# A change to a kernel

A Trainium2 kernel in raw Bass. Each change is traced through the code before it is run; then its result is given, and at the end why.

## The inputs

From the reference program:

~~~python
D_MODEL = 1024
BATCH = 1
SEQ = 512
DEPTH = 2
PLE_DIM = 256
ROPE_THETA = 500000.0
MAX_POS_OFFSET = 4096
A_HEAD_DIM = 64
A_HEADS = D_MODEL // (2 * A_HEAD_DIM)
A_ROT = A_HEAD_DIM // 4
A_PATTERNS = ((128, 1), (512, 4), (2048, 16))
B_HEADS = D_MODEL // 128
B_Q_LORA = 3 * D_MODEL // 8
B_KV_LORA = D_MODEL // 4
B_NOPE = 64
B_ROPE = 32
B_V = 64
C_HEAD_DIM = 64
C_HEADS = D_MODEL // (2 * C_HEAD_DIM)
C_ROT = C_HEAD_DIM // 4
D_FF = 256 * math.ceil(8 * D_MODEL / 3 / 256)
CONV_WIDTH = 3
Q_BLOCK = 128
LN_EPS = 1e-5
RMS_EPS = 1e-6
NEG_INF = -1e30
N_AB = (DEPTH + 1) // 2
N_C = DEPTH // 2
ALPHA = (2 * DEPTH) ** 0.25
BETA = (8 * DEPTH) ** -0.25
A_WIDTH = A_HEADS * A_HEAD_DIM
AB_IN = 3 * A_WIDTH + B_Q_LORA + B_KV_LORA + B_ROPE
AB_MIX = A_WIDTH + B_HEADS * B_V
C_QK = C_HEADS * 2 * C_HEAD_DIM
C_MIX = C_HEADS * 2 * C_HEAD_DIM
N_BRANCH = 4
BRANCH_WIDTH = D_MODEL // N_BRANCH
HEAD_DIM = 64
NSA_HEADS = BRANCH_WIDTH // HEAD_DIM
NSA_CMP_LEN = 32
def setup_inputs(seed=0):
    out = dict(first_inputs(seed))
    for name, value in second_inputs(seed + 1).items():
        if name != "x":
            out[name + "_2"] = value
    return out
def setup_inputs(seed=0):
    import zlib
    import numpy as np
    out = dict(_drawn_inputs(seed))
    spreads = {}
    factors = {'ab_q_norm': 8.0,
     'ab_kv_norm': 8.0,
     'c_subln': 8.0,
     'ffn_conv_b': 7.645,
     'cmp_pos_2': 5.358,
     'cmp_b1_2': 21.996,
     'cmp_b2_2': 8.0}
    for name, (base, spread) in spreads.items():
        noise = np.random.default_rng([zlib.crc32(name.encode()), seed]).standard_normal(out[name].shape)
        drawn = base * np.exp(spread * noise) if base else spread * noise
        out[name] = __import__('jax').numpy.asarray(drawn.astype(out[name].dtype))
    for name, factor in factors.items():
        out[name] = (out[name] * factor).astype(out[name].dtype)
    return out
~~~

## The kernel

This version passes the check below. Parts that the changes do not touch are left out, as marked.

~~~python
import math
from contextlib import ExitStack
import numpy as np
import concourse.bass as bass
from concourse import mybir
F32 = mybir.dt.float32
F32R = mybir.dt.float32r
BF16 = mybir.dt.bfloat16
I32 = mybir.dt.int32
ALU = mybir.AluOpType
ACT = mybir.ActivationFunctionType
AX_X = mybir.AxisListType.X
P = 128
S = 512
D = 1024
KD = D // P
ST = S // P
DEPTH = 2
HD = 64
A_HEADS = 8
B_HEADS, B_NOPE, B_ROPE, B_QK = 8, 64, 32, 96
Q_LORA, KV_LORA = 384, 256
C_HEADS = 8
FF = 256 * math.ceil(8 * D / 3 / 256)
KF = FF // P
PLE = 256
LN_EPS, RMS_EPS = 1e-5, 1e-6
ALPHA = (2 * DEPTH) ** 0.25
LAMBDA_INIT = 0.8 - 0.6 * math.exp(-0.3)
ROPE_THETA, MASK = 500000.0, -1e30
N_BRANCH, BW = 4, 256
CMP_N, CMP_LEN, CMP_STRIDE = 32, 32, 16
PAD = 16
RING = 2
BLK = 1024
KB = 256
class Tally:
    def __init__(self, keys=()):
        self.value = {}
        for key in keys:
            self.add(key)
    def add(self, key):
        assert key not in self.value, key
        self.value[key] = len(self.value) + 1
    def __getitem__(self, key):
        return self.value[key]
# ... lines 47 to 51 left out
    for layer in range(DEPTH):
# ... lines 53 to 60 left out
    for layer in range(DEPTH):
# ... lines 62 to 70 left out
BLOCKS = block_plan()
AT = {key: n for n, key in enumerate(BLOCKS)}
# ... lines 73 to 104 left out
    for n, key in enumerate(BLOCKS):
        kind, at = key[0], key[1:]
# ... lines 107 to 132 left out
        elif kind in ("gate", "up"):
# ... lines 134 to 193 left out
    bias = np.zeros((P, DEPTH), np.float32)
# ... lines 195 to 204 left out
        col = np.zeros(P, np.float32)
        for lo in range(0, P, width):
# ... lines 207 to 217 left out
def table_pack():
# ... lines 219 to 232 left out
    for lo in range(0, P, B_ROPE):
# ... lines 234 to 242 left out
    half = HD // 8
    inv = np.float32(ROPE_THETA) ** (-np.arange(half, dtype=np.float32) / np.float32(half))
    full = np.zeros(P, np.float32)
    for lo in (0, HD):
# ... lines 247 to 259 left out
    bias = np.where(seen, 0.0, MASK).astype(np.float32).reshape(ST, P, 1, CMP_N)
# ... lines 261 to 290 left out
    for layer in range(DEPTH):
# ... lines 292 to 296 left out
UNITS = attention_units()
# ... lines 298 to 304 left out
    for layer in range(DEPTH):
# ... lines 306 to 308 left out
ROPES_1 = len(ROPES) - 5 * DEPTH
ROPE_AT = {key: n for n, key in enumerate(ROPES)}
N_INPUTS, N_LATER = 5, 4
N_CLEAR = 9
# ... lines 313 to 319 stand in the diff
def build(nc, dram, out):
    ctx = ExitStack()
    with ctx:
        def sb(name, shape, dt=F32):
            return ctx.enter_context(nc.sbuf_tensor(name, shape, dt))
        def sem(name):
            return ctx.enter_context(nc.semaphore(name))
        REGION = 134
        ring = sb("ring", [P, RING, BLK])
        w_parts = [sb("w_hi", [P, RING, BLK], F32R), sb("w_lo", [P, RING, BLK], F32R)]
# ... lines 330 to 341 left out
        std = sb("std", [P, 2, S])
        rstd = sb("rstd", [P, 2, S])
        early_sum = rope_tmp[:, 0, :]
# ... lines 345 to 355 left out
        banks = ctx.enter_context(nc.psum_tensor("bank", [P, 8, S], F32))
        psum = [banks[:, i, :] for i in range(8)]
        def place(kb, *shape):
            at, n = int(kb * KB), int(np.prod(shape))
            assert at + n <= REGION * KB
            v = region[:, at:at + n]
            if len(shape) == 2:
                return v.rearrange("p (a b) -> p a b", a=shape[0])
            if len(shape) == 3:
                return v.rearrange("p (a b c) -> p a b c", a=shape[0], b=shape[1])
            if len(shape) == 4:
                return v.rearrange("p (a b c d) -> p a b c d", a=shape[0], b=shape[1], c=shape[2])
            return v
        def parts(name, kb, *shape, base=region_at):
# ... lines 370 to 375 left out
        def col(name, i=0, rows=slice(0, P)):
            return cols[rows, COLS[name] + i:COLS[name] + i + 1]
# ... lines 378 to 383 left out
        ident, ones = tab("ident", P), tab("ones", P)
        perm_a, perm_b = tab("perm_a", P), tab("perm_b", P)
        inv_count = tab("inv_count", 2 * S).rearrange("p (t s) -> p t s", t=2)
        moving = parts("moving", 0, KD, S)
# ... lines 388 to 407 left out
        v_c = place(96, ST, KD * P)
        square = place(64, KD, S)
        hid_kb = 2 * KF
        hid = parts("hid", 32, KF, S)
# ... lines 412 to 417 stand in the diff
        rope_parts = parts("rope", 0, 2, S, base=prob_at)
        sig_p = place(96, KD, S)
        kcvc = prob[:, 0, :]
        blocks_x = prob[:, 1:3, :].rearrange("p t (l n) -> p (t l) n", n=CMP_N)
# ... lines 422 to 448 left out
        full = [sem(f"slot{i}_full") for i in range(RING)]
        split_hi, split_ready = sem("split_hi"), sem("split_ready")
        hi_ready, parts_ready = sem("hi_ready"), sem("parts_ready")
        x_in = [sem(f"x_in{i}") for i in range(KD // 2)]
        hid_hi, hid_parts = sem("hid_hi"), sem("hid_parts")
        later_in, late_in, unit_set = sem("later_in"), sem("late_in"), sem("unit_set")
        half_done, block_done = sem("half_done"), sem("block_done")
        inputs_in = sem("inputs_in")
        setup_dve, setup_act = sem("setup_dve"), sem("setup_act")
        link_dve, link_act = sem("link_dve"), sem("link_act")
        v_stored = sem("v_stored")
        rope_raw, rope_split, rope_perm, roped = sem("rope_raw"), sem("rope_split"), sem("rope_perm"), sem("roped")
        lat_raw, qb_stored, kb_stored = sem("lat_raw"), sem("qb_stored"), sem("kb_stored")
        squared, summed, std_ready, normed = sem("squared"), sem("summed"), sem("std_ready"), sem("normed")
        scored, maxed, exped, scaled = sem("scored"), sem("maxed"), sem("exped"), sem("scaled")
# ... lines 464 to 469 stand in the diff
        p_loaded, ple_sig, ple_term, x_ple = sem("p_loaded"), sem("ple_sig"), sem("ple_term"), sem("x_ple")
        kpe_spread = sem("kpe_spread")
        inverted, p0_scaled = sem("inverted"), sem("p0_scaled")
        c_inverse, c_spread = sem("c_inverse"), sem("c_spread")
        constants_bf = sem("constants_bf")
        stored, prepared, spread = sem("stored"), sem("prepared"), sem("spread")
        compress_step, cleared, gated = sem("compress_step"), sem("cleared"), sem("gated")
        sig_ready, merged, merge_link, x_next = sem("sig_ready"), sem("merged"), sem("merge_link"), sem("x_next")
        out_stored = sem("out_stored")
        T = {}
        T["v"] = Tally([("A", i) for i in range(4)] + [("B", i) for i in range(4)] + [("C", i) for i in range(8)])
        T["squared"], T["summed"], T["std"], T["normed"] = Tally(), Tally(), Tally(), Tally()
        for n in range(5):
            T["squared"].add(("lat", n))
        for j in range(2):
            T["summed"].add(("lat", j)), T["std"].add(("lat", j))
        for n in range(5):
            T["normed"].add(("lat", n))
        def plan_ln(i):
# ... lines 489 to 494 stand in the diff
        for g in range(2):
            T["summed"].add(("C", g)), T["std"].add(("C", g))
        plan_ln(2), plan_ln(3)
        for i in range(DEPTH + 1):
            for n in range(KD):
                T["squared"].add(("rms", i, n)), T["normed"].add(("rms", i, n))
            T["summed"].add(("rms", i)), T["std"].add(("rms", i))
        T["parts"] = Tally([("x", 0, n) for n in range(KD)] + [("lat", n) for n in range(5)])
        for layer in range(DEPTH):
# ... lines 504 to 508 left out
        for layer in range(DEPTH):
# ... lines 510 to 514 left out
        for layer in range(DEPTH):
            for key in ["gsig", "fl", "ln", "gcol", "vs", "vw", "fq0", "fq1", "fk0", "fk1", "hidk", "hidv", "pool0", "pool1", "cmp_exp", "fv0", "fv1",
                        "fv2", "fv3", "cx0", "cx1", "cb0", "cb1",
                        "pm0", "pm1", "pm2", "pm3", *[f"sr{t}" for t in range(8)], *[f"sg{t}" for t in GATE_ORDER]]:
                T["stored"].add((key, layer))
            for key in ["kcvc", "small", "kskw", "vsvw", "blocks", "hid", "vc", "decay", "cmp_shift", "cmp_p", "cmp_pt", "pooled",
                        "cu0", "cu1", "convy0", "convy1"]:
                T["prepared"].add((key, layer))
# ... lines 523 to 528 stand in the diff
        def done(key):
            return AT[key] + 1
        def both(parts, at):
            return parts[0][at], parts[1][at]
        @block.sync
        def _(sp):
            for s in range(RING):
# ... lines 536 to 542 left out
            with sp.Fori(1, len(BLOCKS) // RING) as it:
                for s in range(RING):
                    sp.wait_ge(split_ready, 2 * RING * it + 2 * (s - RING + 1))
                    sp.dma_start(ring[:, s, :], dram["weights"][RING * it + s]).then_inc(full[s], 16)
            for n in range(len(BLOCKS) // RING * RING, len(BLOCKS)):
                sp.wait_ge(split_ready, 2 * (n - RING + 1))
                sp.dma_start(ring[:, n % RING, :], dram["weights"][n]).then_inc(full[n % RING], 16)
            for n in range(KD):
                sp.wait_ge(normed, T["normed"][("rms", DEPTH, n)])
# ... lines 552 to 554 left out
        def _(pe):
            def half_of(n, h):
                pe.wait_ge(split_ready, 2 * n + (h + 1))
# ... lines 558 to 560 left out
            def passes(bank, lhs, rhs, start, stop):
                pe.matmul(bank, lhs[0], rhs[0], start=start, stop=False, skip_group_check=True)
                pe.matmul(bank, lhs[0], rhs[1], start=False, stop=False, skip_group_check=True)
                return pe.matmul(bank, lhs[1], rhs[0], start=False, stop=stop, skip_group_check=True)
            def cols_of(pair, lo, n):
                return pair[0][:, lo:lo + n], pair[1][:, lo:lo + n]
            def project(key, bank, rhs, ready=None):
                w = arrived(key)
                for k in range(KD):
                    if k == KD // 2:
                        mm.then_inc(half_done, 1)
                        arrived(key, 1)
                    if ready:
                        pe.wait_ge(parts_ready, T["parts"][ready + (k,)])
                    mm = passes(bank, cols_of(w, k * P, P), rhs(k), k == 0, k == KD - 1)
# ... lines 576 to 581 stand in the diff
                    k, p = divmod(j, 3)
                    if j == 12:
                        mm.then_inc(half_done, 1)
                        arrived(key, 1)
                    mm = pe.matmul(bank, cols_of(w, k * P, P)[p == 2], moved(k)[p == 1], start=(j == 0), stop=(j == 23),
                                   skip_group_check=True)
                if part == 2:
                    mm.then_inc(block_done, 1)
            def turn_pairs(job, matrix, rows, raw, n=S):
# ... lines 591 to 594 left out
                bank = psum[4 + g % 2][0:rows, 0:n]
                if g >= ROPES_1:
                    pe.matmul(bank, matrix[0:rows, 0:rows], raw, start=True, stop=True).then_inc(rope_perm, 1)
# ... lines 598 to 601 left out
                pe.matmul(bank, lhs, rope_parts[1][0:rows, g % 2, :], start=False, stop=True).then_inc(rope_perm, 1)
# ... lines 603 to 629 left out
            def heads_in_pairs(units, q, k, v, extra, causal=False, seed=None, between=None):
                turns = [(u, i) for u in units for i in range(ST)]
                halves = [(u, h) for u in units for h in range(2)]
                def values(u, h, tiles):
                    g = GROUP_AT[u]
                    opens = not seed or u[0] == "fox"
                    last = 2 * h + 1 if causal else ST - 1
# ... lines 637 to 676 left out
            def heads_blended(units, q, k, v):
                turns = [(u, i) for u in units for i in range(ST)]
                def values(u, t):
# ... lines 680 to 683 left out
                    mm = pe.matmul(psum[6 + g % 2], v(u, t), pt[:, g % 2, t, :], start=(t == 0), stop=(t == ST - 1),
                                   skip_group_check=True)
# ... lines 686 to 689 left out
                for n, (u, i) in enumerate(turns):
# ... lines 691 to 695 left out
                    for kt in range(ST):
                        mm = pe.transpose(psum[4 + t % 2][:, kt * P:kt * P + P], blend_slot(t, 0)[:, kt * P:kt * P + P], ident)
                    mm.then_inc(turned, 1)
                    if n >= ST:
# ... lines 700 to 718 stand in the diff
                    mm = pe.matmul(bank[:], ones, tile(n), start=(n == 0), stop=(n == count - 1))
                mm.then_inc(summed, 1)
            def mixer_out(i):
                layer = i // 2
                for n in range(KD):
# ... lines 724 to 747 stand in the diff
                    def down(b, it, first=False, last=False):
                        half_of(4 * it + (d0 + b), 0)
                        w = both(w_parts, np.s_[:, (d0 + b) % RING, :])
                        if h == 0:
                            pe.wait_ge(hid_parts, 8 * it + (2 * b + 2 + KF * layer))
                        for j in range(2):
                            if j:
                                mm.then_inc(half_done, 1)
                                half_of(4 * it + (d0 + b), 1)
                            tile = both(hid, np.s_[:, 8 * it + (2 * b + j), :])
# ... lines 758 to 768 stand in the diff
            def project_p(layer, half):
                key = ("pleproj", layer, half)
                w = arrived(key)
                for k in range(2):
                    if k:
                        mm.then_inc(half_done, 1)
                        arrived(key, 1)
                    for n in range(4):
                        mm = passes(psum[4 + n][:], cols_of(w, k * S + n * P, P), both(p_parts, np.s_[:, k, :]), k == 0, k == 1)
                mm.then_inc(block_done, 1)
            def per_layer(layer):
# ... lines 780 to 794 stand in the diff
                for t in range(8):
                    if t < 4:
                        pe.wait_ge(v_stored, T["v"][("A", t)])
                    else:
                        pe.wait_ge(rope_raw, ROPE_AT[("qkA", t - 4)] + 1)
                    project(("qkA", t), psum[t % 4][:], moved)
# ... lines 801 to 854 left out
            def heads_ab(kind):
# ... lines 856 to 864 left out
                half = lambda c: slice(HD * c, HD * c + HD)
# ... lines 866 to 1113 left out
        def _(act):
            linked = [0]
            def link(ins):
                linked[0] += 1
                ins.then_inc(link_act, 1)
                act.wait_ge(link_act, linked[0])
# ... lines 1120 to 1137 left out
            def deviation(key, bank, count, eps, buf):
                act.wait_ge(summed, T["summed"][key])
                act.activation(std[:, buf, :], bank[:], ACT.Sqrt, bias=eps, scale=1.0 / count).then_inc(std_ready, 1)
            def attention(units, causal=False, masked=False, between=None):
# ... lines 1142 to 1149 left out
                for n, (u, i) in enumerate(turns):
                    t = TURN_AT[(u, i)]
                    w = (i + 1) * P if causal else S
                    for c in range(2):
# ... lines 1154 to 1157 left out
                        act.activation(p, p if masked else psum[2 * (t % 2) + c][:, 0:w], ACT.Exp, bias=negmax[:, at:at + 1],
                                       scale=-1.0 if masked else 1.0, accum_out=rowsum[:, at:at + 1]).then_inc(exped, 1)
# ... lines 1160 to 1220 left out
            def mixer_a():
# ... lines 1222 to 1231 left out
                for n in range(5):
                    act.activation(lat_square[:, n, :], lat[:, n, :], ACT.Square).then_inc(squared, 1)
                deviation(("lat", 0), psum[6], Q_LORA, col("eps_rms"), 0)
                deviation(("lat", 1), psum[7], KV_LORA, col("eps_rms"), 1)
            def mixer_b():
                act.wait_ge(block_done, done(("qup", 0)))
                for r in range(2):
                    raw(("qB", r), q_rope[:, r, :], psum[r][:], B_QK ** -0.5)
                for h in range(B_HEADS):
                    act.wait_ge(block_done, done(("qup", 1 + h // 4)))
                    bank = psum[2 + h // 2 if h < 4 else 4 + h // 2]
                    act.activation(q_b[0:B_NOPE, h, :], bank[HD * (h % 2):HD * (h % 2) + HD, :], ACT.Copy,
                                   scale=B_QK ** -0.5).then_inc(qb_stored, 1)
                act.wait_ge(block_done, done(("kvk", 0)))
                for h in range(B_HEADS):
                    act.activation(k_b[0:B_NOPE, h, :], psum[h // 2][HD * (h % 2):HD * (h % 2) + HD, :],
                                   ACT.Copy).then_inc(kb_stored, 1)
                values(range(4), ("kvv", 0), lambda i: v_ab[:, i, :], lambda i: psum[4 + i])
            def split_mix(layer, last, tiles):
                act.wait_ge(block_done, done(last))
# ... lines 1252 to 1267 stand in the diff
                n0 = AT[("gate", layer, 0)]
                act.wait_ge(p_loaded, 16 * (layer + 1))
                upper(("p", layer), p_parts[0][:, :, :], p_in_t)
                with act.Fori(0, KF // 2) as it:
                    for par in range(2):
                        w1 = COLS["conv_w"] + layer * 3 * KF + KF + par
                        b = COLS["conv_b"] + layer * KF + par
                        act.wait_ge(block_done, 4 * it + (n0 + 2 * par + 1))
                        act.activation(conv_t[:, par, :], psum[par][:], ACT.Identity,
                                       scale=cols[:, bass.ds(2 * it + w1, 1)],
                                       bias=cols[:, bass.ds(2 * it + b, 1)]).then_inc(conv_mid, 1)
                        act.wait_ge(conv_done, 2 * it + (par + 1 + KF * layer))
                        act.activation(gelu_t[:, par, :], conv_t[:, par, :], ACT.Gelu_apprx_tanh).then_inc(gelu_done, 1)
                        act.wait_ge(hid_ready, 2 * it + (par + 3 + KF * layer))
                        act.activation(hid[0][:, 2 * it + par, :], gelu_t[:, par, :], ACT.Copy).then_inc(hid_hi, 1)
            def per_layer(layer):
                for n in range(KD):
                    act.wait_ge(block_done, done(("plegate", layer, n)))
# ... lines 1286 to 1315 left out
            def gain(i, n):
# ... lines 1317 to 1320 left out
                if i < DEPTH:
                    act.activation(gained[0][:, n, :], x[:, n, :], ACT.Copy,
                                   scale=col("norm2_g", KD * i + n)).then_inc(hi_ready, 1)
# ... lines 1324 to 1333 left out
            def project_second(layer):
# ... lines 1335 to 1346 left out
                for c in range(2):
                    rows = slice(HD * c, HD * c + HD)
                    ins = act.activation(blocks[rows, :, 0, c, :], blocks_x[rows], ACT.Copy)
# ... lines 1350 to 1424 left out
        def _(dve):
            linked = [0]
            def link(ins):
                linked[0] += 1
                ins.then_inc(link_dve, 1)
                dve.wait_ge(link_dve, linked[0])
# ... lines 1431 to 1446 left out
            def inverse(dst, src, rows):
                link(dve.transpose(dst, src))
                few = inverse_tmp[rows, :]
                link(dve.reciprocal(few, dst.rearrange("p (b r) -> p b r", r=32)[:, :, 0]))
                link(dve.transpose(dst, few.unsqueeze(2).broadcast_to([rows.stop - rows.start, S // 32, 32])))
            def normalize(key, tiles, gains, buf, behind=None, first=None, bank=None):
                dve.wait_ge(std_ready, T["std"][key])
                inverse(rstd[:, buf, :], std[:, buf, :], slice(0, P))
                by = rstd[:, buf, :] if bank is None else bank
                if first:
                    first()
                for n, (dst, src) in enumerate(tiles):
                    if bank is not None and n >= 3:
                        dve.wait_ge(parts_ready, T["parts"][("h2", key[1], n - 3)])
                    dve.scalar_tensor_tensor(out=dst, in0=src, scalar=gains(n), in1=by, op0=ALU.mult,
                                             op1=ALU.mult).then_inc(normed, 1)
                    if behind and n >= 2:
                        behind(n - 2)
                for n in range(max(len(tiles) - 2, 0) if behind else len(tiles), len(tiles)):
                    behind(n)
# ... lines 1467 to 1563 left out
            def mixed_steps():
                def split(n):
                    dve.wait_ge(block_done, done(("kvv", 0)))
                    dve.wait_ge(attended, GROUP_AT[("A" if n < 4 else "B", n % 4)] + 1)
                    split_here(("mix", 0, n), n, mix[:, n, :])
                return [(0 if n < 4 else ST * (n - 3) + 4, lambda n=n: split(n)) for n in range(KD)]
            def latent_steps():
                steps = []
                for j, (name, lo, hi) in enumerate((("q_norm", 0, 3), ("kv_norm", 3, 5))):
                    def scale(j=j, name=name, lo=lo, hi=hi):
# ... lines 1574 to 1576 left out
                for n in range(5):
                    def split(n=n):
                        if n == 0:
                            dve.wait_ge(block_done, done(("kpe", 0)))
                            dve.wait_ge(normed, T["normed"][("lat", 4)])
                        split_here(("lat", n), n, lat[:, n, :])
# ... lines 1583 to 1593 left out
            def heads_ab(kind):
                if kind == "A":
                    dve.wait_ge(later_in, 16 * N_LATER)
                attention([u for u in UNITS if u[0] == kind], lambda u: mix[:, (0 if u[0] == "A" else 4) + u[1], :],
                          masked=kind == "A", first=latent_steps() if kind == "A" else mixed_steps())
            def add_early(tiles, n, early, summed_all):
                ins = dve.tensor_tensor(early_sum, tiles[:, 0, :] if n == 1 else early_sum, tiles[:, n, :], ALU.add)
                if n == early - 1:
# ... lines 1602 to 1637 stand in the diff
                    dve.tensor_tensor(x[:, n, :], hi.bitcast(F32), lo.bitcast(F32), ALU.add)
            def feed_forward(i):
                layer = i // 2
                n0 = AT[("gate", layer, 0)]
                w = COLS["conv_w"] + layer * 3 * KF
                lower(("p", layer), both(p_parts, np.s_[:, :, :]), p_in_t)
                with dve.Fori(0, KF // 2) as it:
                    for par in range(2):
# ... lines 1646 to 1656 left out
                        dve.wait_ge(block_done, 4 * it + (n0 + 2 * par + 2))
                        dve.tensor_tensor(gelu_t[:, par, :], gelu_t[:, par, :], psum[2 + par][:],
                                          ALU.mult).then_inc(hid_ready, 1)
# ... lines 1660 to 1681 left out
            def heads_c():
# ... lines 1683 to 1705 left out
                last = len(turns) - 1
# ... lines 1707 to 1709 left out
                for g in range(2):
# ... lines 1711 to 1713 left out
                    ins = dve.transpose(rstd[:, g, :], inverse_tmp[:, :].unsqueeze(2).broadcast_to([P, S // 32, 32]))
# ... lines 1715 to 1723 left out
            def lower_gained(i, n):
                hi, lo = both(gained, np.s_[:, n, :])
# ... lines 1726 to 1872 left out
            def heads_second(layer):
                def gate(u, c, i):
# ... lines 1875 to 1877 left out
                attention([u for u in UNITS if len(u) == 3 and u[1] == layer],
                          lambda u: mix[:, (6 if u[0] == "fox" else 0) + u[2], :], causal=True, gate=gate,
                          first=convolution_steps(layer))
            def merge(layer):
# ... lines 1882 to 1888 left out
                n0 = AT[("merge", layer, 0, 0)]
                with dve.Fori(0, KD // 4) as it:
                    for d in range(4):
# ... lines 1892 to 1894 left out
                        for i in range(N_BRANCH):
                            ins = dve.tensor_tensor(t[:, i, :], t[:, i, :], psum[4 + i][:], ALU.mult)
                        ins.then_inc(merge_link, 1)
                        dve.wait_ge(merge_link, 16 * it + (4 * d + 1 + 32 * layer))
                        ins = dve.tensor_tensor(t[:, 0:2, :], t[:, 0:2, :], t[:, 2:4, :], ALU.add)
                        ins.then_inc(merge_link, 1)
                        dve.wait_ge(merge_link, 16 * it + (4 * d + 2 + 32 * layer))
                        ins = dve.tensor_tensor(t[:, 0, :], t[:, 0, :], t[:, 1, :], ALU.add)
                        ins.then_inc(merge_link, 1)
                        dve.wait_ge(merge_link, 16 * it + (4 * d + 3 + 32 * layer))
                        hi, lo = both(acc, np.s_[:, 4 * it + d, :])
# ... lines 1906 to 1930 left out
        def _(pool):
            pool.memset(unit[:, :], 1.0).then_inc(unit_set, 1)
            pool.wait_ge(unit_set, 1)
            def split(s, n, used=None):
                pool.wait_ge(full[s], 16 * (n // RING) + 16 if isinstance(n, int) else used[0])
                for h, spent in enumerate((half_done, block_done)):
                    at = slice(h * BLK // 2, (h + 1) * BLK // 2)
                    if used:
                        pool.wait_ge(spent, used[1])
                    pool.tensor_tensor(w_parts[0][:, s, at], ring[:, s, at], unit[:, 0:1].broadcast_to([P, BLK // 2]),
                                       ALU.mult).then_inc(split_hi, 1)
                    pool.wait_ge(split_hi, 2 * n + (h + 1))
                    pool.tensor_tensor(w_parts[1][:, s, at], ring[:, s, at], w_parts[0][:, s, at].bitcast(F32),
                                       ALU.subtract).then_inc(split_ready, 1)
            def split_blocks(lo, hi):
                with pool.Fori(lo // RING, hi // RING) as it:
                    for s in range(RING):
                        split(s, RING * it + s, (16 * it + 16, RING * it + (s - RING + 1)))
            def scale_first(units):
                turns = [(u, i) for u in units for i in range(ST)]
                for n, turn in enumerate(turns):
                    t = TURN_AT[turn]
                    at = 2 * (t % 4)
# ... lines 1954 to 1971 stand in the diff
    nc = bacc.Bacc("TRN2", target_bir_lowering=False, num_devices=1)
    arrays = host_layout({k: np.asarray(v) for k, v in inputs.items()})
    dram = {name: nc.dram_tensor("in_" + name, a.shape, mybir.dt.from_np(a.dtype), kind="ExternalInput").ap()
            for name, a in arrays.items()}
# ... lines 1976 to 1978 left out
    return np.ascontiguousarray(got.transpose(2, 1, 0).reshape(1, S, D))
~~~

## The check

Each version is built for the chip and then run in the instruction-level simulator with its race detector on. The run must end, and the outputs must be finite and agree with the reference within bounds. A version can fail by a data race, a semaphore race, a deadlock, NaN or inf, wrong values, a read of memory that it has not written, or a refusal by the build. The simulator fills memory that was never written with NaN and refuses most reads of bytes that still belong to an earlier tile.

## Change 1, to the kernel above

~~~diff
--- before.py
+++ after.py
@@ -313,7 +313,8 @@
 SETUP = {"rest": 8, "lam_sums": 10, "all": 13}
 _c2 = round((2 * math.pi - 6.28125) * 2 ** 21) / 2 ** 21
 TWO_PI = (6.28125, _c2, 2 * math.pi - 6.28125 - _c2)
-EARLY, EARLY_DOWN = 6, 4
+EARLY = 4
+CENTRED = 4
 EARLY_RMS = (7, 7, 7)
 AHEAD = 2
 GATE_ORDER = (2, 3, 4, 5, 0, 1, 6, 7)
@@ -412,6 +413,8 @@
         conv_t = place(32 + 2 * hid_kb, 2, S)
         gelu_t = place(36 + 2 * hid_kb, 2, S)
         z_ffn = place(16, KD, S)
+        square_sum, late_sum, drift, drift_sq = (place(120 + 2 * j, S) for j in range(4))
+        square_late = place(0, 4, S)
         gained = parts("gained", 80, KD, S)
         p_in_t = place(40 + 2 * hid_kb, 2, S)
         p_parts = parts("p", 0, 2, S, base=prob_at)
@@ -464,6 +467,9 @@
         turned, pt_stored, weighed, attended = sem("turned"), sem("pt_stored"), sem("weighed"), sem("attended")
         z_ready, mean_ready, centered = sem("z_ready"), sem("mean_ready"), sem("centered")
         z_summed, squares_summed = sem("z_summed"), sem("squares_summed")
+        shift_ready, shifted, prescaled, down_out = sem("shift_ready"), sem("shifted"), sem("prescaled"), sem("down_out")
+        square_added, late_summed, variance = sem("square_added"), sem("late_summed"), sem("variance")
+        drift_squared, drift_ready, recentered = sem("drift_squared"), sem("drift_ready"), sem("recentered")
         conv_mid, conv_done, gelu_done, hid_ready = (sem("conv_mid"), sem("conv_done"), sem("gelu_done"),
                                                      sem("hid_ready"))
         conv_mid2 = sem("conv_mid2")
@@ -489,6 +495,15 @@
             for n in range(KD):
                 T["squared"].add(("ln", i, n)), T["normed"].add(("ln", i, n))
             T["summed"].add(("ln", i)), T["std"].add(("ln", i))
+            for n in range(1, KD if i % 2 else KD - 1):
+                T["square_added"].add((i, n))
+            for n in range(direct(i)):
+                T["shifted"].add((i, n))
+            for n in range(direct(i), KD):
+                T["prescaled"].add((i, n))
+        def direct(i):
+            return 4 if i % 2 else 5
+        T["square_added"], T["shifted"], T["prescaled"] = Tally(), Tally(), Tally()
         plan_ln(0), plan_ln(1)
         for n in range(C_HEADS):
             T["squared"].add(("C", n)), T["normed"].add(("C", n))
@@ -523,6 +538,8 @@
         first_c = TURN_AT[("C", 0), 0]
         def blend_slot(t, c):
             return work[:, 2 * (t % 3) + c, :]
+        def scaled_bank(i, n):
+            return psum[(4, 6, 2, 3)[2 * (i % 2) + n % 2]][:]
         def out_bank(u):
             return psum[6] if len(u) == 3 else psum[6 + GROUP_AT[u] % 2]
         block = ctx.enter_context(nc.Block())
@@ -576,6 +593,21 @@
                 mm.then_inc(block_done, 1)
             def moved(k):
                 return both(moving, np.s_[:, k, :])
+            def project_pair(first, two_banks, ready):
+                w = [both(w_parts, np.s_[:, (first + h) % RING, :]) for h in range(2)]
+                for h in range(2):
+                    half_of(first + h, 0)
+                for k in range(KD):
+                    if k == KD // 2:
+                        for h in range(2):
+                            half_of(first + h, 1)
+                    pe.wait_ge(parts_ready, T["parts"][ready + (k,)])
+                    for h in range(2):
+                        mm = passes(two_banks[h], cols_of(w[h], k * P, P), moved(k), k == 0, k == KD - 1)
+                        if k == KD - 3:
+                            mm.then_inc(half_done, 1)
+                        if k == KD - 1:
+                            mm.then_inc(block_done, 1)
             def project_third(key, bank, part):
                 w = arrived(key)
                 for j in range(8 * part, 8 * part + 8):
@@ -700,19 +732,26 @@
                         values(turns[n - ST][0], i)
                 for i in range(ST):
                     values(units[-1], i)
-            def add_mean(i, tile, first=False, last=False):
-                return pe.matmul(psum[6][:], ones, tile, start=first, stop=last, skip_group_check=True)
-            def add_early_mean(i):
+            def shift_of(i):
                 pe.wait_ge(z_summed, i + 1)
-                add_mean(i, early_sum, first=True)
+                pe.matmul(psum[6][:], ones, early_sum, start=True, stop=True).then_inc(shift_ready, 1)
             def residual_norm(i):
+                pe.wait_ge(square_added, T["square_added"][(i, 3 if i % 2 else 6)])
                 if i % 2 == 0:
-                    add_early_mean(i)
-                for n in range(EARLY_DOWN if i % 2 else EARLY, KD):
+                    pe.wait_ge(late_summed, i // 2 + 1)
+                    pe.matmul(psum[5][:], ones, late_sum, start=True, stop=False, skip_group_check=True)
+                for n in range(4 if i % 2 else KD - 1, KD):
                     pe.wait_ge(z_ready, KD * i + n + 1)
-                    mm = add_mean(i, (z_ffn if i % 2 else z)[:, n, :], last=(n == KD - 1))
+                    mm = pe.matmul(psum[5][:], ones, (z_ffn if i % 2 else z)[:, n, :], start=(i % 2 == 1 and n == 4),
+                                   stop=(n == KD - 1), skip_group_check=True)
                 mm.then_inc(mean_ready, 1)
-                sum_squares(("ln", i), psum[7], KD, lambda n: square[:, n, :])
+                if i % 2:
+                    pe.wait_ge(square_added, T["square_added"][(i, KD - 1)])
+                mm = pe.matmul(psum[7][:], ones, square_sum, start=True, stop=(i % 2 == 1), skip_group_check=True)
+                if i % 2 == 0:
+                    pe.wait_ge(squared, T["squared"][("ln", i, KD - 1)])
+                    mm = pe.matmul(psum[7][:], ones, square_late[:, 3, :], start=False, stop=True, skip_group_check=True)
+                mm.then_inc(summed, 1)
             def sum_squares(key, bank, count, tile, names=None):
                 for n in range(count):
                     pe.wait_ge(squared, T["squared"][names(n) if names else key + (n,)])
@@ -724,24 +763,29 @@
                     if n >= 4:
                         pe.wait_ge(z_ready, KD * i + n - 3)
                     project(("mixout", layer, n), psum[n % 4][:], moved, ready=("mix", layer) if n == 0 else None)
+                    if n == 4:
+                        shift_of(i)
             def feed_forward(i):
                 layer = i // 2
                 n0 = AT[("gate", layer, 0)]
-                with pe.Fori(0, KF // 2) as it:
+                pe.wait_ge(hid_ready, KF * layer + 1)
+                project_pair(n0, (psum[0][:], psum[2][:]), ("ln", i - 1))
+                def gate_and_up(it, par):
+                    pe.wait_ge(hid_ready, 2 * it + (par + 1 + KF * layer))
+                    for half in range(2):
+                        b = n0 + 2 * par + half
+                        half_of(4 * it + b, 0)
+                        w = both(w_parts, np.s_[:, b % RING, :])
+                        for k in range(KD):
+                            if k == KD // 2:
+                                mm.then_inc(half_done, 1)
+                                half_of(4 * it + b, 1)
+                            mm = passes(psum[2 * half + par][:], cols_of(w, k * P, P), moved(k), k == 0, k == KD - 1)
+                        mm.then_inc(block_done, 1)
+                gate_and_up(0, 1)
+                with pe.Fori(1, KF // 2) as it:
                     for par in range(2):
-                        pe.wait_ge(hid_ready, 2 * it + (par + 1 + KF * layer))
-                        for half in range(2):
-                            b = n0 + 2 * par + half
-                            half_of(4 * it + b, 0)
-                            w = both(w_parts, np.s_[:, b % RING, :])
-                            for k in range(KD):
-                                if k == KD // 2:
-                                    mm.then_inc(half_done, 1)
-                                    half_of(4 * it + b, 1)
-                                if par == half == 0:
-                                    pe.wait_ge(parts_ready, T["parts"][("ln", i - 1, k)])
-                                mm = passes(psum[2 * half + par][:], cols_of(w, k * P, P), moved(k), k == 0, k == KD - 1)
-                            mm.then_inc(block_done, 1)
+                        gate_and_up(it, par)
                 for h in range(2):
                     banks = psum[4:8] if h == 0 else psum[0:4]
                     d0 = AT[("down", layer, h, 0)]
@@ -758,11 +802,13 @@
                             for n in range(4):
                                 mm = passes(banks[n][:], cols_of(w, j * S + n * P, P), tile, first and j == 0,
                                             last and j == 1)
+                                if h == 1 and b == 6 and j == 1 and n < 3:
+                                    mm.then_inc(down_out, 1)
                         mm.then_inc(block_done, 1)
                     for b in range(3):
                         down(b, 0, first=(b == 0))
                     if h == 1:
-                        add_early_mean(i)
+                        shift_of(i)
                     with pe.Fori(0, 2) as it:
                         for b in range(3, 7):
                             down(b, it)
@@ -780,15 +826,17 @@
                 for n in range(KD):
                     if n == 0:
                         pe.wait_ge(parts_ready, T["parts"][("p", layer)])
-                        pe.wait_ge(std_ready, T["std"][("ln", 2 * layer + 1)])
+                        pe.wait_ge(centered, CENTRED * (2 * layer + 2))
+                        pe.wait_ge(drift_ready, 2 * layer + 2)
                         project_p(layer, 0)
+                        project_pair(AT[("plegate", layer, 0)], (psum[0][:], psum[1][:]), ("ln", 2 * layer + 1))
                     if n == 5:
                         pe.wait_ge(x_ple, KD * layer + 4)
                         project_p(layer, 1)
                     if n >= 4:
                         pe.wait_ge(ple_sig, KD * layer + n - 3)
-                    project(("plegate", layer, n), psum[n % 4][:], moved,
-                            ready=("ln", 2 * layer + 1) if n == 0 else None)
+                    if n >= 2:
+                        project(("plegate", layer, n), psum[n % 4][:], moved)
             def mixer_a():
                 tokens_values([("vA", i) for i in range(4)], moved, [psum[i][:] for i in range(4)], S, 2, ready=("x", 0))
                 pe.wait_ge(inputs_in, 16 * N_INPUTS)
@@ -1252,16 +1300,39 @@
                 for n in tiles:
                     act.wait_ge(normed, T["normed"][("C", n)])
                     upper(("mix", layer, n), moving[0][:, n, :], mix[:, n, :])
+            def scaled_ahead(i):
+                tiles = z_ffn if i % 2 else z
+                act.wait_ge(block_done, done(("down", i // 2, 0, 0) if i % 2 else ("mixout", i // 2, 0)))
+                for n in range(direct(i), KD):
+                    act.activation(tiles[:, n, :], x[:, n, :], ACT.Copy, scale=ALPHA).then_inc(prescaled, 1)
             def norm_squares(i):
                 src = z_ffn if i % 2 else z
+                scaled_ahead(i)
+                through_bank = range(1, 4 if i % 2 else KD - 1)
                 for n in range(KD):
-                    act.wait_ge(centered, KD * i + n + 1)
-                    act.activation(square[:, n, :], src[:, n, :], ACT.Square).then_inc(squared, 1)
-                deviation(("ln", i), psum[7], D, col("eps_ln"), 0)
+                    if n < direct(i):
+                        act.wait_ge(shifted, T["shifted"][(i, n)])
+                    else:
+                        act.wait_ge(z_ready, KD * i + n + 1)
+                    if n == 0:
+                        dst = square_sum
+                    elif n in through_bank:
+                        if n >= 3:
+                            act.wait_ge(square_added, T["square_added"][(i, n - 2)])
+                        dst = psum[4 + n % 2][:]
+                    else:
+                        dst = square_late[:, n - 4, :]
+                    act.activation(dst, src[:, n, :], ACT.Square).then_inc(squared, 1)
+                act.wait_ge(mean_ready, i + 1)
+                act.activation(drift, psum[5][:], ACT.Copy, scale=1.0 / D).then_inc(drift_ready, 1)
+                act.wait_ge(drift_ready, i + 1)
+                act.activation(drift_sq, drift, ACT.Square).then_inc(drift_squared, 1)
+                act.wait_ge(variance, i + 1)
+                act.activation(std[:, 0, :], std[:, 1, :], ACT.Sqrt, bias=col("eps_ln")).then_inc(std_ready, 1)
                 name = ("ln_mix_b", "ln_ffn_b")[i % 2]
                 for n in range(KD):
                     act.wait_ge(normed, T["normed"][("ln", i, n)])
-                    act.activation(moving[0][:, n, :], src[:, n, :], ACT.Identity,
+                    act.activation(moving[0][:, n, :], scaled_bank(i, n), ACT.Identity,
                                    bias=col(name, KD * (i // 2) + n)).then_inc(hi_ready, 1)
             def feed_forward(i):
                 layer = i // 2
@@ -1602,36 +1673,103 @@
                     ins.then_inc(summed_all, 1)
                 else:
                     link(ins)
+            def shift(i, n):
+                tiles = z_ffn if i % 2 else z
+                return dve.scalar_tensor_tensor(out=tiles[:, n, :], in0=psum[6][:], scalar=-1.0 / (EARLY * P),
+                                                in1=tiles[:, n, :], op0=ALU.mult, op1=ALU.add)
+            def add_squares(i, n):
+                dve.wait_ge(squared, T["squared"][("ln", i, n)])
+                if n > 1:
+                    dve.wait_ge(square_added, T["square_added"][(i, n - 1)])
+                src = square_late[:, n - 4, :] if i % 2 and n >= 4 else psum[4 + n % 2][:]
+                dve.tensor_tensor(square_sum, src, square_sum, ALU.add).then_inc(square_added, 1)
             def residual(i):
                 layer = i // 2
-                for n in range(KD):
+                tiles = z_ffn if i % 2 else z
+                def bank_of(n):
                     if i % 2 == 0:
                         dve.wait_ge(block_done, done(("mixout", layer, n)))
-                        bank = psum[n % 4]
+                        return psum[n % 4][:]
+                    if n < 4:
+                        dve.wait_ge(block_done, done(("down", layer, 0, KF // 2 - 1)))
+                        return psum[4 + n][:]
+                    if n < KD - 1:
+                        dve.wait_ge(down_out, 6 * layer + n)
                     else:
-                        dve.wait_ge(block_done, done(("down", layer, n // 4, KF // 2 - 1)))
-                        bank = psum[4 + n] if n < 4 else psum[n - 4]
-                    tiles = z_ffn if i % 2 else z
-                    dve.scalar_tensor_tensor(out=tiles[:, n, :], in0=x[:, n, :], scalar=ALPHA, in1=bank[:],
+                        dve.wait_ge(block_done, done(("down", layer, 1, KF // 2 - 1)))
+                    return psum[n - 4][:]
+                def add_product(n):
+                    dve.tensor_tensor(tiles[:, n, :], bank_of(n), tiles[:, n, :], ALU.add).then_inc(z_ready, 1)
+                for n in range(direct(i)):
+                    dve.scalar_tensor_tensor(out=tiles[:, n, :], in0=x[:, n, :], scalar=ALPHA, in1=bank_of(n),
                                              op0=ALU.mult, op1=ALU.add).then_inc(z_ready, 1)
-                    early = EARLY_DOWN if i % 2 else EARLY
-                    if 0 < n < early:
+                    if 0 < n < EARLY:
                         dve.wait_ge(z_ready, KD * i + n + 1)
-                        add_early(tiles, n, early, z_summed)
+                        add_early(tiles, n, EARLY, z_summed)
+                dve.wait_ge(shift_ready, i + 1)
+                dve.wait_ge(z_ready, KD * i + direct(i))
+                for n in range(direct(i)):
+                    shift(i, n).then_inc(shifted, 1)
+                for n in range(direct(i), KD):
+                    dve.wait_ge(prescaled, T["prescaled"][(i, n)])
+                    ins = shift(i, n)
+                link(ins)
+                if i % 2:
+                    for n in range(1, 4):
+                        add_squares(i, n)
+                    for n in range(4, KD):
+                        add_product(n)
+                    for n in range(4, KD):
+                        add_squares(i, n)
+                    return
+                add_squares(i, 1)
+                add_squares(i, 2)
+                add_product(5)
+                add_squares(i, 3)
+                dve.wait_ge(z_ready, KD * i + 6)
+                link(dve.tensor_tensor(late_sum, z[:, 4, :], z[:, 5, :], ALU.add))
+                add_squares(i, 4)
+                add_squares(i, 5)
+                add_product(6)
+                dve.wait_ge(z_ready, KD * i + 7)
+                dve.tensor_tensor(late_sum, late_sum, z[:, 6, :], ALU.add).then_inc(late_summed, 1)
+                add_squares(i, 6)
+                add_product(7)
             def norm(i):
                 t = z_ffn if i % 2 else z
-                dve.wait_ge(mean_ready, i + 1)
-                for n in range(KD):
-                    dve.scalar_tensor_tensor(out=t[:, n, :], in0=psum[6][:], scalar=-1.0 / D, in1=t[:, n, :],
+                gain, bias = (("ln_mix_g", "ln_mix_b"), ("ln_ffn_g", "ln_ffn_b"))[i % 2]
+                def centre(n):
+                    dve.scalar_tensor_tensor(out=t[:, n, :], in0=psum[5][:], scalar=-1.0 / D, in1=t[:, n, :],
                                              op0=ALU.mult, op1=ALU.add).then_inc(centered, 1)
-                gain, bias = (("ln_mix_g", "ln_mix_b"), ("ln_ffn_g", "ln_ffn_b"))[i % 2]
                 def lower_biased(n):
                     hi, lo = both(moving, np.s_[:, n, :])
                     dve.wait_ge(hi_ready, T["parts"][("ln", i, n)])
-                    dve.scalar_tensor_tensor(out=lo, in0=t[:, n, :], scalar=col(bias, KD * (i // 2) + n), in1=hi.bitcast(F32),
-                                             op0=ALU.add, op1=ALU.subtract).then_inc(parts_ready, 1)
-                normalize(("ln", i), [(t[:, n, :], t[:, n, :]) for n in range(KD)],
-                          lambda n: col(gain, KD * (i // 2) + n), 0, lower_biased)
+                    dve.scalar_tensor_tensor(out=lo, in0=scaled_bank(i, n), scalar=col(bias, KD * (i // 2) + n),
+                                             in1=hi.bitcast(F32), op0=ALU.add, op1=ALU.subtract).then_inc(parts_ready, 1)
+                dve.wait_ge(drift_ready, i + 1)
+                dve.wait_ge(z_ready, KD * i + KD)
+                early = 1 if i % 2 else 2
+                for n in range(early):
+                    centre(n)
+                dve.wait_ge(drift_squared, i + 1)
+                dve.wait_ge(summed, T["summed"][("ln", i)])
+                dve.scalar_tensor_tensor(out=std[:, 1, :], in0=psum[7][:], scalar=1.0 / D, in1=drift_sq, op0=ALU.mult,
+                                         op1=ALU.subtract).then_inc(variance, 1)
+                for n in range(early, CENTRED):
+                    centre(n)
+                dve.wait_ge(std_ready, T["std"][("ln", i)])
+                inverse(rstd[:, 0, :], std[:, 0, :], slice(0, P))
+                dve.wait_ge(centered, CENTRED * (i + 1))
+                for n in range(KD):
+                    if n >= 2:
+                        lower_biased(n - 2)
+                        dve.wait_ge(parts_ready, T["parts"][("ln", i, n - 2)])
+                    if n >= CENTRED:
+                        dve.wait_ge(recentered, (KD - CENTRED) * i + n - CENTRED + 1)
+                    dve.scalar_tensor_tensor(out=scaled_bank(i, n), in0=t[:, n, :], scalar=col(gain, KD * (i // 2) + n),
+                                             in1=rstd[:, 0, :], op0=ALU.mult, op1=ALU.mult).then_inc(normed, 1)
+                lower_biased(KD - 2)
+                lower_biased(KD - 1)
                 dve.wait_ge(parts_ready, T["parts"][("ln", i, KD - 1)])
                 for n in range(KD):
                     hi, lo = both(moving, np.s_[:, n, :])
@@ -1954,18 +2092,30 @@
                     pool.wait_ge(inverted, n + 1)
                     pool.tensor_tensor(blend_slot(t, 0), blend_slot(t, 0), rownorm[:, at:at + 1].broadcast_to([P, S]),
                                        ALU.mult).then_inc(p0_scaled, 1)
+            def recentre(i):
+                tiles = z_ffn if i % 2 else z
+                pool.wait_ge(drift_ready, i + 1)
+                for n in range(CENTRED, KD):
+                    pool.tensor_tensor(tiles[:, n, :], tiles[:, n, :], drift, ALU.subtract).then_inc(recentered, 1)
+            def split_up_to(lo, hi):
+                even = min(-(-lo // RING) * RING, hi)
+                for n in range(lo, even):
+                    split(n % RING, n, (16 * (n // RING) + 16, n - RING + 1))
+                whole = max(hi // RING * RING, even)
+                if whole > even:
+                    split_blocks(even, whole)
+                for n in range(whole, hi):
+                    split(n % RING, n, (16 * (n // RING) + 16, n - RING + 1))
             for s in range(RING):
                 split(s, s)
-            ahead = AT[("mixout", 1, 0)] + RING
-            split_blocks(RING, ahead // RING * RING)
-            for n in range(ahead // RING * RING, ahead):
-                split(n % RING, n, (16 * (n // RING) + 16, n - RING + 1))
-            scale_first([u for u in UNITS if u[0] == "C"])
-            for n in range(ahead, -(-ahead // RING) * RING):
-                split(n % RING, n, (16 * (n // RING) + 16, n - RING + 1))
-            split_blocks(-(-ahead // RING) * RING, len(BLOCKS) // RING * RING)
-            for n in range(len(BLOCKS) // RING * RING, len(BLOCKS)):
-                split(n % RING, n, (16 * (n // RING) + 16, n - RING + 1))
+            at = RING
+            for key, between in ((("gate", 0, 0), lambda: recentre(0)), (("pleproj", 0, 0), lambda: recentre(1)),
+                                 (("mixout", 1, 0), lambda: scale_first([u for u in UNITS if u[0] == "C"])),
+                                 (("gate", 1, 0), lambda: recentre(2)), (("pleproj", 1, 0), lambda: recentre(3))):
+                split_up_to(at, AT[key] + RING)
+                at = AT[key] + RING
+                between()
+            split_up_to(at, len(BLOCKS))
 def kernel(**inputs):
     import concourse.bacc as bacc
     from concourse.bass_utils import run_bass_kernel_spmd
~~~

### Trace

1. Hunks in order.
- Constants: `EARLY` 6 to 4, `EARLY_DOWN` gone, `CENTRED = 4`.
- Region views: `square_sum`, `late_sum`, `drift`, `drift_sq` at 120, 122, 124, 126; `square_late` at 0.
- Eleven semaphores; tallies `square_added`, `shifted`, `prescaled`; `direct(i)` is 5 (even) or 4 (odd).
- `scaled_bank`: banks 4/6 (even), 2/3 (odd).
- PE: `project_pair`, `shift_of` (bank 6), new `residual_norm` (banks 5, 7), peeled first gate/up pair, `down_out`, new waits in `per_layer`.
- ACT: `scaled_ahead`; squares into banks 4/5 and SBUF; drift, its square, Sqrt.
- DVE: new `residual` and `norm`.
- Pool: `recentre`, `split_up_to`.

2. Space. KF = 22, so `hid_kb` = 44. `hid` ends at 32+88 = 120, `conv_t` is 120..124, `gelu_t` is 124..128, `p_in_t` is 128..132. The four new 2-unit views cover exactly `conv_t` and `gelu_t`. For odd i, ACT writes `square_sum` only after `shifted`, hence after the feed-forward work on those bytes. The next feed-forward writes `conv_t` after block `n0+1`, which needs `parts_ready`, after every read of the sums and drift. `square_late` is 0..8, the first four tiles of `moving[0]`. For even i only index 3 is written (n=7), after `z_ready` 8i+8, which follows mixout 7. For odd i, all gate/up matmuls are over. Where `z` lies, and what else lies at 120..128 in the mixers, is left out.

3. Tallies. `square_added` gets n=1..6 (even) and 1..7 (odd). DVE increments 1,2,3,4,5,6 for even and 1..3 then 4..7 for odd, so the order matches. `shifted` gets 5/4, increments `range(direct(i))`. `prescaled` gets 3/4, likewise. The tallies exist before `plan_ln(0)`.

4. Is the algebra right? The shift is psum[6]/(4·128), the mean of tiles 0..3, so their shifted sum is zero up to rounding. All eight tiles are shifted; 5..7 (even) or 4..7 (odd) as ALPHA·x before their product is added. Bank 5 then needs only tiles 4..7: even has `late_sum` = z4+z5+z6 plus z7, odd has 4..7. Variance is sumsq/D − drift². Even squares are n=0..6 in `square_sum` plus n=7 from `square_late[:, 3]`; odd has all eight in `square_sum`. Each tile is recentred once: DVE 0..3, Pool 4..7. The values agree.

5. Does the even residual lock? Mixout 4 needs `z_ready` 8i+1. `shift_of` needs `z_summed`, issued at n=3. DVE issues product 4, waits `shift_ready`, then shifts. ACT has prescaled 5..7 after mixout 0. Square 3 waits added(1); `add_product(5)` gives z_ready 6; square 5 needs that and added(3), both before `add_squares(5)`. `add_product(6)` precedes square 6, which precedes `add_squares(6)`. No cycle.

6. Odd i. Down has 3 + 2·4 = 11 blocks. `down_out` fires at b=6, j=1, n<3 in both trips: 3, then 4, 5, 6. DVE waits 6·layer+4, +5, +6 for banks 0, 1, 2: exactly the second trip's increments. In layer 1 the values are 10, 11, 12 over a base of 6. Tile 7 waits for the last block. The Trainium skill says matmuls complete in program order.

7. PSUM banks. Could ACT overwrite bank 4 or 5 before DVE reads it? For n≥3, ACT waits `square_added(n-2)`, the same bank's previous read. Odd banks 4..7 held products 0..3; `shifted` follows `z_summed`, after all four were read. PE writes bank 5 after added(6) or added(3), the last square through that bank in either case. Could ACT and DVE read bank 5 together, which the Trainium skill's PSUM page counts as a collision? DVE `norm` waits `drift_ready`, set by ACT's drift read; the following ACT square reads SBUF. Closed.

8. Scaled banks. At n≥2, DVE runs `lower_biased(n-2)`, which waits `hi_ready` (ACT's read done), then waits `parts_ready` before rewriting that bank. Even banks 4/6 stand apart from PE's 0/2 and 1/3; down touches 4..7 only after `hid_parts`. Odd banks 2/3 meet plegate 2 and 3. Those `project` calls carry no ready argument, but `project_pair` already waited for all eight parts, the last issued by `lower_biased(7)`. Its own banks 0/1 were read before z_ready 8i+8. `project_p` writes 4..7 after four `centered` increments of this i and `drift_ready`; the variance read of bank 7 precedes `centre(1)` on the strict-FIFO DVE.

9. SBUF hazards. `recentre` rewrites tiles 4..7 after `drift_ready`. ACT's squares precede drift on its queue, and PE's tile reads precede `mean_ready`, itself after `late_summed` and `z_ready`. DVE waits `recentered` 4i+n−3 before tile n. `scaled_ahead` for odd i reads x and writes the old low parts: down block 0 needs `hid_parts`, made by DVE after the x additions that read them. For even i, mixout 0 waited for all mix parts. DVE reads of its own results: `link(ins)` follows the last shift, `z_ready` precedes centring and `late_sum` sums, and `square_added(n-1)` precedes each running addition. `std[:, 1]` goes DVE to ACT by `variance`; its next DVE write follows `std_ready`.

10. Weight ring with `project_pair`. Both slots hold first and first+1. Splitting first+1 needs `half_done` and `block_done` at least `first`, met by the preceding block. `half_done` fires at k=5, past the first half's last use at k=3; `block_done` at k=7; one of each per block. The 0..1 pair plus `n >= 2` covers all eight plegates.

11. Does Pool block PE? Before `recentre(0)`, blocks gate 0 and up 0 are split, requiring only mixouts. Before `recentre(1)`, pleproj and plegate 0 are split; plegate 1 waits on `drift_ready` 2, which PE's earlier `residual_norm(1)` enables. Layer 1 repeats this, and `scale_first` keeps its position. `split_up_to` handles odd ends singly and the rest in even pairs: no block twice or missed.

12. Legality. Every DVE instruction has at most one PSUM tensor input; PSUM outputs are fp32; Pool touches only SBUF; SBUF inputs all start at partition 0. The Copy activation uses an immediate scale.

13. No fault found. The riskiest new access is DVE's normalized output into banks 2/3 before plegate reuses them, closed by `pe.wait_ge(parts_ready, T["parts"][ready + (k,)])` in `project_pair`. The remaining doubt is the unseen layout of `z` and of region 120..128 during the mixers. The forecast is a pass.

Verdict before the run: it passes the check (chance of passing: 82 in 100).

### Result

The version passed the check. It also gave the right result on a Trainium2 chip.

## Why change 1 passed

A near version failed with a data race:

~~~text
PsumBankConflict: PSUM bank conflict (core 0): DVE READ(bank) and the earlier Activation READ(bank) both use PSUM bank 5, partitions 0-31, and nothing orders them: the earlier instruction is Activation instruction #188 and engine DVE is only synchronized with Activation instructions through #185.
Prior Instruction I-10440 : ACT Activation out=[dt.float32@region_set+31744:[[34304, 128], [1, 512]]] in=[dt.float32@bank_set+2560:[[4096, 128], [1, 512]], 0, 0.0009765625, 0] func=ActivationFunctionType.Copy  update:S[drift_ready]++1
[cut]
~~~

From that version to this one:

~~~diff
--- before.py
+++ after.py
@@ -1325,6 +1325,7 @@
                     act.activation(dst, src[:, n, :], ACT.Square).then_inc(squared, 1)
                 act.wait_ge(mean_ready, i + 1)
-                act.activation(drift_sq, psum[5][:], ACT.Square, scale=1.0 / D).then_inc(drift_squared, 1)
                 act.activation(drift, psum[5][:], ACT.Copy, scale=1.0 / D).then_inc(drift_ready, 1)
+                act.wait_ge(drift_ready, i + 1)
+                act.activation(drift_sq, drift, ACT.Square).then_inc(drift_squared, 1)
                 act.wait_ge(variance, i + 1)
                 act.activation(std[:, 0, :], std[:, 1, :], ACT.Sqrt, bias=col("eps_ln")).then_inc(std_ready, 1)
@@ -1746,5 +1747,5 @@
                     dve.scalar_tensor_tensor(out=lo, in0=scaled_bank(i, n), scalar=col(bias, KD * (i // 2) + n),
                                              in1=hi.bitcast(F32), op0=ALU.add, op1=ALU.subtract).then_inc(parts_ready, 1)
-                dve.wait_ge(mean_ready, i + 1)
+                dve.wait_ge(drift_ready, i + 1)
                 dve.wait_ge(z_ready, KD * i + KD)
                 early = 1 if i % 2 else 2
~~~

The easiest place to break is bank 5 after `mean_ready`. ACT copies the mean from `psum[5][:]` into `drift`, and DVE's `centre(n)` reads the same bank. The skill's PSUM page states the deciding rule: two engines may not use one bank and quadrant at once, two reads included.

The line that holds is `dve.wait_ge(drift_ready, i + 1)`, because the increment sits on ACT's copy itself. ACT's next instruction squares `drift` in SBUF, so no ACT read of bank 5 is left when DVE starts centring.

The near version had `dve.wait_ge(mean_ready, i + 1)`. That orders DVE only behind PE. ACT read bank 5 twice there, once for `drift_sq` and once for `drift`. The message names the second: instruction #188, the Copy that updates `drift_ready`, while DVE is synchronized with ACT only through #185. The DVE read is likely `centre(0)`; the message gives no id for it.

With the square placed after the copy, reading `drift` instead of bank 5 matters too. Had it still read bank 5 after the copy, the wait on `drift_ready` would not cover it (not run). In the passing order, `act.wait_ge(drift_ready, i + 1)` makes the copy's result safe for ACT's own square.

The trace in hindsight. Step 7 decided it: it asked about ACT and DVE reading bank 5 together and closed it with `drift_ready` and the SBUF square, the pair the near version's message names.

Step 1 is false in "Eleven semaphores": the diff adds ten.

Step 7 is false in "the last square through that bank in either case": for even i, square 6 goes to bank 4 and the last through bank 5 is square 5. Waiting for added(6) covers it, so the conclusion stands; added(3) is right for odd i.

Steps 2 and 13 left open the place of `z` and the mixers' use of 120 to 128; the pass found no clash there. Step 11 rested on the left-out block order around `pleproj` and `plegate`.

To carry over. When a change lets two engines read one PSUM bank after a matmul, check that the second reader waits on the first reader's last access to that bank and not only on the matmul.
